# A change to a kernel

A Trainium2 kernel in Tile. Each change is traced through the code before it is run; then its result is given, and at the end why.

## The inputs

From the reference program:

~~~python
D_MODEL = 1024
BATCH = 1
SEQ = 256
DEPTH = 2
HEAD_DIM = 64
BLOCK = 128
DIFF_HEADS = 6
DIFF_QK_DIM = HEAD_DIM // 2
DIFF_V_DIM = HEAD_DIM
DIFF_WIDTH = DIFF_HEADS * DIFF_V_DIM
GMLP_GROUPS = 4
GMLP_GROUP_DIM = 64
GMLP_WIDTH = GMLP_GROUPS * GMLP_GROUP_DIM
CHUNK = 128
SWA_HEADS = 6
SWA_KV_HEADS = 2
SWA_GROUP = SWA_HEADS // SWA_KV_HEADS
SWA_WIDTH = SWA_HEADS * HEAD_DIM
WINDOW = 128
MIX_WIDTH = DIFF_WIDTH + GMLP_WIDTH + SWA_WIDTH
IN_SIZES = (DIFF_HEADS * 2 * DIFF_QK_DIM, DIFF_HEADS * 2 * DIFF_QK_DIM, DIFF_WIDTH,
            GMLP_WIDTH, GMLP_WIDTH,
            SWA_WIDTH, SWA_KV_HEADS * HEAD_DIM, SWA_KV_HEADS * HEAD_DIM)
IN_WIDTH = 384 + 384 + 384 + 256 + 256 + 384 + 128 + 128
D_FF = ((-(-8 * D_MODEL // 3) + 255) // 256) * 256
PLE_DIM = 256
N_ATTN_HEADS = DIFF_HEADS + SWA_HEADS
ALIBI_MAX_EXP = 8.0
EPS = 1e-6
NEG_INF = -1e30
GRID_W = 64
CTX_LEN = 256
N_MOD = 6
NORM_EPS = 1e-6
LN_EPS = 1e-5
A_WIDTH = 3 * D_MODEL // 4
A_HEAD_DIM = 64
def setup_inputs(seed=0):
    out = dict(first_inputs(seed))
    for name, value in second_inputs(seed + 1).items():
        if name != "x":
            out[name + "_2"] = value
    return out
def setup_inputs(seed=0):
    import zlib
    import numpy as np
    out = dict(_drawn_inputs(seed))
    spreads = {}
    factors = {'lam_q2': 6.922,
     'gmlp_ln_b': 4.791,
     'swa_sinks': 5.246,
     'g_ple_gate': 4.035,
     'ctx_2': 18.218,
     'c_ctx_2': 13.943,
     'l0_mod_b_2': 6.396,
     'l0_norm1_2': 8.0,
     'l0_w2_2': 64.0,
     'l0_a0_2': 8.0,
     'l0_a2_2': 8.0,
     'l0_k_k_2': 64.0,
     'l0_k_a_2': 8.0,
     'l0_lnx_g_2': 64.0,
     'l0_lnx_b_2': 64.0,
     'l0_norm2_2': 64.0,
     'l1_mod_b_2': 35.254,
     'l1_norm1_2': 64.0,
     'l1_q_norm_2': 64.0,
     'l1_k_norm_2': 64.0,
     'l1_dw_b_2': 200.0,
     'l1_cn_g_2': 200.0,
     'l1_cn_b_2': 200.0,
     'l1_norm2_2': 64.0,
     'norm_f_2': 21.856,
     'l0_w0_2': 8.0,
     'l0_pq_2': 5.933,
     'l0_sk1_2': 5.891,
     'l0_sk2_2': 5.916,
     'l0_pu_2': 7.067,
     'l0_pv_2': 5.769,
     'l1_mod_w_2': 3.025,
     'l1_w_in_2': 3.629,
     'l1_dw_w_2': 8.0,
     'l1_w_out_2': 3.601,
     'l1_pq_2': 5.638,
     'l1_sk1_2': 5.602,
     'l1_sk2_2': 5.706,
     'l1_pu_2': 6.71,
     'l1_pv_2': 5.676}
    for name, (base, spread) in spreads.items():
        noise = np.random.default_rng([zlib.crc32(name.encode()), seed]).standard_normal(out[name].shape)
        drawn = base * np.exp(spread * noise) if base else spread * noise
        out[name] = jnp.asarray(drawn.astype(out[name].dtype))
    for name, factor in factors.items():
        out[name] = (out[name] * factor).astype(out[name].dtype)
    return out
~~~

## The kernel

This version passes the check below. Parts that the changes do not touch are left out, as marked.

~~~python
import math
from contextlib import ExitStack
import numpy as np
import concourse.bass as bass
import concourse.tile as tile
from concourse import mybir
F = mybir.dt.float32
R = mybir.dt.float32r
BF = mybir.dt.bfloat16
I32 = mybir.dt.int32
U32 = mybir.dt.uint32
AF = mybir.ActivationFunctionType
OP = mybir.AluOpType
AX = mybir.AxisListType
PSUM = bass.MemoryType.PSUM
DRAM = bass.MemoryType.DRAM
D = 1024
T = 256
DFF = 2816
NFF = DFF // 128
EPS = 1e-6
# ... lines 22 to 24 left out
FILL = dict(pro0=0, att0=0, win0=0, ffn0=6, ple0="110", pro1="110", att1=4, win1=4, ffn1=2, ple1="110", shift="10",
            prep=12, chain=8, hid=1, gate=2, val="1110")
LAG = 2
PRI = 300
# ... lines 29 to 34 stand in the diff
PAT = dict(ffn0="vgv", ffn1="vgv", hid="gv", gate="vvg", val="vvg")
def pack_fm(w):
    k, n = w.shape
    return np.ascontiguousarray(w.reshape(k // 128, 128, n // 128, 128).transpose(2, 1, 0, 3))
# ... lines 39 to 46 left out
def prep(i):
# ... lines 48 to 50 left out
    for l in range(2):
        w = i["w_in"][l]
        aq, ak, av, bu, bv, cq, ck, cv = np.split(w, np.cumsum([384, 384, 384, 256, 256, 384, 128]), axis=1)
        cq = cq.reshape(D, 2, 3, 64).transpose(0, 2, 1, 3).reshape(D, 384)
# ... lines 55 to 59 left out
        a[f"wffi{l}"] = np.ascontiguousarray(np.stack([g, u], 1).reshape(2 * NFF, 128, 8, 128))
        a[f"wffo{l}"] = i["w_ffn_out"][l].reshape(NFF, 128, D)
# ... lines 62 to 64 left out
        a[f"gcol{l}"] = np.ascontiguousarray(
            np.stack([cols(i[n][l]) for n in ("g_pre_mix", "g_pre_ffn", "g_ple_gate")], 1))
        a[f"grow{l}"] = np.stack([i[n][l] for n in ("g_post_mix", "g_post_ffn", "g_ple_post")])
        a[f"lam{l}"] = np.stack([i[n][l] for n in ("lam_q1", "lam_q2", "lam_k1", "lam_k2")])
        a[f"gsub{l}"] = i["g_diff_sub"][l]
        a[f"lnw{l}"] = np.stack([i["gmlp_ln_g"][l], i["gmlp_ln_b"][l]])
# ... lines 71 to 73 left out
    a["ctx"] = i["ctx_2"][0]
    a["cT"] = np.ascontiguousarray(
        np.stack([i["c_2"][0], i["c_ctx_2"]]).reshape(2, 8, 128).transpose(2, 1, 0))
# ... lines 77 to 94 left out
        np.stack([cols(g(n)[d]) for n in ("w0", "a0") for d in range(2)], 1))
# ... lines 96 to 103 left out
    st = r_ < c_
# ... lines 105 to 111 left out
    sm = np.ones((128, T), np.float32)
# ... lines 113 to 139 left out
    dist = np.abs(q - np.arange(T)[None, None, :]).astype(np.float32)
    a["dist"] = np.ascontiguousarray(np.stack([dist, np.where(dist <= 128, dist, np.float32(1e32))], 1))
    return {k: np.ascontiguousarray(v, dtype=np.float32) for k, v in a.items()}
class K:
    def __init__(self, tc, A):
        self.tc, self.nc, self.A = tc, tc.nc, A
        self.es = ExitStack()
# ... lines 147 to 152 left out
        self.filler = self.mark = self.vmark = None
        self.nf = {}
        self.nC, self.lk = 4, None
        self.nA = 2
        self.spare, self.beside = None, {}
        self.flush, self.gbank = [], ()
        self.x = None
        self.sm = self.pool("small", 4)
        self.dram = self.es.enter_context(tc.tile_pool(name="dram", bufs=2, space=DRAM))
        self.ps = self.es.enter_context(tc.tile_pool(name="ps", bufs=1, space=PSUM))
        nc = self.nc
        self.ident = self.const.tile([128, 128], F, name="ident")
# ... lines 165 to 175 left out
    def pool(self, name, bufs, stack=None, side=None):
        return (stack or self.es).enter_context(
            self.tc.tile_pool(name=name, bufs=bufs, reuse_waits="tile", **({"side": side} if side else {})))
# ... lines 179 to 185 left out
    def hold(self):
        self.held = ExitStack()
        self.x = self.pool("held", 1, self.held, "right").tile([128, 2, D], F, name="held")
        return self.x
    def drop(self):
        self.held.close()
        self.x = None
# ... lines 193 to 199 left out
    def phase(self, name, side=None):
        k = self
        class P:
            def __enter__(s):
                s.es = ExitStack()
                s.old, k.act = k.act, k.pool(name, 1, s.es, side)
                return k.act
            def __exit__(s, *a):
                k.act = s.old
                s.es.close()
        return P()
    def engines(self, pat):
        self.pat, self.np = pat, 0
    def fill(self, kind):
        n = FILL[kind]
        if isinstance(n, str):
            self.nf[kind] = self.nf.get(kind, -1) + 1
            n = int(n[self.nf[kind] % len(n)])
        if n:
            self.steps(n)
# ... lines 220 to 223 left out
    def side(self, l, n):
        if l in self.beside:
            for _ in range(n):
                next(self.beside[l], None)
# ... lines 228 to 235 left out
    def bank(self, i):
        return self.ps.tile([128, 512], F, name=f"bank{i}", tag=f"bank{i}", bufs=1)
# ... lines 238 to 242 left out
    def psT(self):
        return self.cycle("T", 2, 2)
    def psC(self):
        return self.cycle("C", 4, self.nC)
# ... lines 247 to 254 left out
        return self.strm.tile([128, 1024], F, name="raw", tag="raw", bufs=self.nraw)
    def raw(self, src, shape):
        raw = self.rawt()
        n = int(np.prod(shape[1:]))
        self.wq.dma_start(raw[:, :n], src)
        return raw[:, :n].rearrange("p (a b) -> p a b", a=shape[1])
    def load(self, src, shape):
        nc = self.nc
        n = int(np.prod(shape[1:]))
        raw = self.strm.tile([128, 1024], F, name="raw", tag="raw", bufs=self.nraw)
        self.wq.dma_start(raw[:, :n], src)
        hi = self.strm.tile([128, 1024], R, name="whi", tag="whi", bufs=self.nsplit)
        lo = self.strm.tile([128, 1024], R, name="wlo", tag="wlo", bufs=self.nsplit)
        nc.scalar.copy(hi[:, :n], raw[:, :n])
        self.less(lo[:, :n], raw[:, :n], hi[:, :n], self.pat[self.np % len(self.pat)])
        self.np += 1
        if self.lk:
            self.fill(self.lk)
        if len(shape) == 3:
            return [t[:, :n].rearrange("p (a b) -> p a b", a=shape[1]) for t in (hi, lo)]
        return [hi[:, :n], lo[:, :n]]
# ... lines 276 to 278 left out
    def mm_cols(self, out, w, hT, start, stop, nk=8):
# ... lines 280 to 282 left out
    def mm_rows(self, acc, f, w, first, last):
        hs = [slice(h * 512, (h + 1) * 512) for h in range(2)]
        todo = [(acc[t][h], f[i][:, t * 128:(t + 1) * 128], w[0][:, hs[h]], first and i == 0, False)
                for t in range(2) for i in range(2) for h in range(2)]
        todo += [(acc[t][h], f[0][:, t * 128:(t + 1) * 128], w[1][:, hs[h]], False, last)
                 for t in range(2) for h in range(2)]
        self.mms(todo)
    def rsqrt(self, src, n, scale, eps, parts=128, pool=None):
        nc, v = self.nc, self.nc.vector
        pool = pool or self.sm
        t = pool.tile([128, 4, n], F, name=f"rs{n}", tag=f"rs{n}", bufs=2 if n < 64 else 1)
        a, h, y, w = (t[:parts, j] for j in range(4))
        v.tensor_scalar(a, src, float(scale), float(eps), op0=OP.mult, op1=OP.add)
        v.tensor_scalar(w.bitcast(I32), a.bitcast(I32), 1, None, op0=OP.logical_shift_right)
        v.tensor_scalar(y.bitcast(I32), w.bitcast(I32), -1.0, float(0x5F3759DF), op0=OP.mult, op1=OP.add)
        v.tensor_scalar(h, a, -0.5, None, op0=OP.mult)
        for _ in range(3):
            v.tensor_mul(w, y, y)
            v.tensor_mul(w, w, h)
            v.scalar_tensor_tensor(y, w, 1.5, y, op0=OP.add, op1=OP.mult)
        return y
# ... lines 304 to 306 left out
    def sumsq(self, src, acc, scr=None):
        if scr is None:
            scr = self.act.tile([128, D], BF, name="sqs", tag="sqs", bufs=1)
        n = src.shape[-1]
        self.nc.scalar.activation(scr[:, :n], src, AF.Square, accum_out=acc)
    def normT(self, x, mul, add=None, hT=None):
        nc = self.nc
        ss = self.sm.tile([128, 2], F, name="ss")
        for t in range(2):
            self.sumsq(x[:, t], ss[:, t:t + 1])
        r = self.rsqrt(ss, 2, 1.0 / D, EPS)
        xn = self.act.tile([128, 2, D], F, name="xn", tag="xn", bufs=1)
        for t in range(2):
# ... lines 320 to 325 stand in the diff
            hT = [self.act.tile([128, 8, T], R, name="hT" + s, tag="hT" + s, bufs=1) for s in "hl"]
        for k in range(nk):
            if k % 2 == 0:
                ps = self.psT()
            o = ps[:, (k % 2) * T:(k % 2 + 1) * T]
            for t in range(2):
                nc.tensor.transpose(o[:, t * 128:(t + 1) * 128], xn[:, t, k * 128:(k + 1) * 128], self.ident)
            self.split(o, hT, k0 + k, mul[:, k:k + 1] if mul is not None else None,
                       add[:, k:k + 1] if add is not None else None)
        return hT
    def split(self, o, hT, k, mul=None, add=None):
        nc = self.nc
        hi, lo = hT[0][:, k], hT[1][:, k]
        if add is not None:
            tmp = self.act.tile([128, T], F, name="spl", tag="spl", bufs=2)
            nc.vector.tensor_scalar(tmp, o, mul, add, op0=OP.mult, op1=OP.add)
            nc.scalar.copy(hi, tmp)
            nc.vector.tensor_sub(lo, tmp, hi)
        elif mul is not None:
            nc.scalar.activation(hi, o, AF.Copy, scale=mul)
            nc.vector.scalar_tensor_tensor(lo, o, mul, hi.bitcast(F), op0=OP.mult, op1=OP.subtract)
        else:
            nc.scalar.copy(hi, o)
            nc.vector.tensor_sub(lo, o, hi.bitcast(F))
    def fm(self, hT, w, m, nk=8):
        wp = self.load(w[m].rearrange("p a b -> p (a b)"), [128, nk, 128])
        ps = self.psA()
        o = ps[:, :T]
        self.mm_cols(o, wp, hT, True, True, nk)
        return o
    def tm(self, hT, w, n, nk=8):
        nch, kp, nc_ = w.shape[1], w.shape[3], w.shape[4]
        if nc_ == 512:
            out = [self.psC() for _ in range(2)]
        else:
            b = self.psC()
            out = [b[:, t * nc_:(t + 1) * nc_] for t in range(2)]
        for c in range(nch):
            wp = self.load(w[n, c].rearrange("p a b -> p (a b)"), [128, kp, nc_])
            todo = []
            for q in range(2):
                for j in range(kp):
                    k = c * kp + j
                    for t in range(2):
                        for i in range(2 - q):
                            todo.append((out[t], hT[i][:, k, t * 128:(t + 1) * 128], wp[q][:, j],
# ... lines 372 to 374 left out
    def bcast(self, src, n, name, bufs=1, pool=None, parts=128):
# ... lines 376 to 378 left out
    def add_normed(self, x, y, grow):
        nc = self.nc
        g = self.bcast(grow, D, "gbc", 1)
        for t in range(2):
            ss = self.sm.tile([128, 3], F, name="ss3")
            for h in range(2):
                self.sumsq(y[t][h], ss[:, h:h + 1])
            nc.vector.tensor_add(ss[:, 2:3], ss[:, 0:1], ss[:, 1:2])
            r = self.rsqrt(ss[:, 2:3], 1, 1.0 / D, EPS)
            for h in range(2):
                tmp = self.act.tile([128, 512], F, name="pn", tag="pn", bufs=2)
                nc.vector.scalar_tensor_tensor(tmp, y[t][h], r, g[:, h * 512:(h + 1) * 512], op0=OP.mult, op1=OP.mult)
                xs = x[:, t, h * 512:(h + 1) * 512]
                (nc.gpsimd if h else nc.vector).tensor_add(xs, xs, tmp)
# ... lines 393 to 395 left out
    def tiles8(self, name):
        return [self.act.tile([128, 8, T], R, name=name + s, tag="hT" + s, bufs=1) for s in "hl"]
    def normed(self, x, mul, add=None):
        hT = self.tiles8("hT")
# ... lines 400 to 411 stand in the diff
            yT = self.mix1(l, hT, p)
            self.nC = 4
            y = [[None, None], [None, None]]
            for n in range(2):
                o = self.tm(yT, A[f"wout{l}"], n)
                for t in range(2):
                    y[t][n] = o[t]
# ... lines 419 to 425 stand in the diff
            acc = [[self.psC() for _ in range(2)] for _ in range(2)]
            wi = A[f"wffi{l}"]
            def rows(m, f):
                self.mm_rows(acc, f, self.load(A[f"wffo{l}"][m], [128, 1024]), m == 0, m == NFF - 1)
            old = None
            for m in range(NFF):
                ps = self.psA()
                for j in range(2):
# ... lines 434 to 442 stand in the diff
                if m:
                    rows(m - 1, old)
                self.fill(f"ffn{l}")
                old = fs
# ... lines 447 to 455 stand in the diff
            nc.scalar.copy(pT[0], pr)
            v.tensor_sub(pT[1], pr, pT[0])
            e = p.tile([128, 2, D], F, name="e")
            for n in range(2):
                o = self.tm(pT, A[f"wpu{l}"], n, 2)
# ... lines 461 to 467 stand in the diff
                for t in range(2):
                    sg = p.tile([128, 512], F, name="sg", bufs=2)
                    nc.scalar.activation(sg, o[t], AF.Tanh, scale=0.5)
                    es_ = e[:, t, n * 512:(n + 1) * 512]
                    v.scalar_tensor_tensor(es_, sg, 1.0, es_, op0=OP.add, op1=OP.mult)
# ... lines 473 to 478 stand in the diff
        nc, A = self.nc, self.A
        lam_init = 0.8 - 0.6 * math.exp(-0.3 * l)
        dist = self.dist
# ... lines 482 to 505 left out
        def project(ms):
            for m in ms:
                o = self.fm(hT, A[f"win_f{l}"], m)
                sc = 32 ** -0.5 if m < 3 else 0.125 if 6 <= m < 9 else 1.0
                nc.scalar.activation(qk[:, m], o, AF.Copy, scale=sc)
# ... lines 511 to 513 left out
        for n, dst in ((0, vv), (1, uv)):
            o = self.tm(hT, A[f"win_t{l}"], n)
            for t in range(2):
                nc.scalar.copy(dst[:, t], o[t])
# ... lines 518 to 561 left out
        st = self.sm.tile([128, 2, 6], F, name="bst")
# ... lines 563 to 573 left out
        ps = self.psA()
# ... lines 575 to 583 left out
        for i in range(3):
            sc = p.tile([128, 2, 2, T], F, name="sc", bufs=3)
            hs = (i, 3 + i)
            for g in range(2):
# ... lines 588 to 592 left out
                nc.vector.scalar_tensor_tensor(sc[:, g], dist[:, 1], -SWA_SLOPES[hs[g]],
                                               ps.rearrange("p (t k) -> p t k", t=2), op0=OP.mult, op1=OP.add)
            mx = self.sm.tile([128, 4, 4], F, name="mx2")
# ... lines 596 to 611 left out
            for g in range(2):
                h = hs[g]
                j = h % 2
                self.fill(f"win{l}")
                self.side(l, SIDE[l])
# ... lines 617 to 620 left out
        self.side(l, 99)
        for i in range(3):
            self.split(av[i], yT, 5 + i)
        self.engines("vg")
        return yT
    def prT(self, pr, p):
        nc = self.nc
        ps = self.psT()
        for kt in range(2):
            for t in range(2):
                nc.tensor.transpose(ps[:, kt * T + t * 128:kt * T + (t + 1) * 128], pr[:, t, kt * 128:(kt + 1) * 128],
                                    self.ident)
# ... lines 633 to 650 stand in the diff
            ps = self.psT() if bank is None else self.bank(bank)
            for k in range(4):
                nc.tensor.matmul(ps[:, k * 128:(k + 1) * 128], col[:, h * 4 + k:h * 4 + k + 1].to_broadcast([128, 128]),
                                 self.ident, start=True, stop=True)
            nc.scalar.copy(out[:, h * 512:(h + 1) * 512], ps)
    def mods0(self):
# ... lines 657 to 664 left out
        nc.vector.tensor_reduce(self.msel, self.ident.rearrange("p (g c) -> p c g", g=4)[:, :2], axis=AX.X, op=OP.add)
        with self.phase("cond") as p:
# ... lines 667 to 669 left out
            nc.scalar.activation(th, c, AF.Tanh, scale=0.5)
            nc.vector.scalar_tensor_tensor(c, th, 1.0, c, op0=OP.add, op1=OP.mult)
            nc.vector.tensor_scalar(self.cond[:, :, :2], c, 0.5, None, op0=OP.mult)
    def mods(self, l, n0, n1, bank=None, tiles=4):
        nc = self.nc
        for n in range(n0, n1):
            ps = self.psA() if bank is None else self.bank(bank)
            for ch in range(4):
                w = self.raw(self.A[f"modw{l}"][n, ch].rearrange("p a b -> p (a b)"), [128, 2, 512])
                for j in range(2):
                    k = 2 * ch + j
                    g = 32 * (k % tiles)
                    nc.tensor.matmul(ps[g:g + 32], self.cond[:, k], w[:, j], start=k < tiles, stop=k >= 8 - tiles,
                                     tile_position=(0, g), skip_group_check=True)
                if ch < 3:
                    yield
            if self.spare:
                row = self.spare.tile([128, D], F, name="h", tag="ha")[:, :512]
            else:
                row = self.strm.tile([128, 512], F, name="mrow", bufs=1)
            r = 32 * tiles
            nc.scalar.copy(row[:r], ps[:r])
            pt = self.psT() if bank is None else self.bank(bank)
            for k in range(4):
                nc.tensor.matmul(pt[:, 2 * k:2 * k + 2], row[:r, k * 128:(k + 1) * 128], self.msel[:r], start=True, stop=True)
            nc.vector.tensor_tensor(self.modc[l][:, 4 * n:4 * n + 4], pt[:, :8].rearrange("p (k c) -> p k c", c=2),
                                    self.modb[:, l, 4 * n:4 * n + 4][:, :, None].to_broadcast([128, 4, 2]), op=OP.add)
            yield
# ... lines 698 to 710 left out
    def peer(self, l, src, dst):
        mul, add = self.modcols(l, 0, 1)
        nc, A, v = self.nc, self.A, self.nc.vector
        NA = 64
        tok = lambda t: t.rearrange("(t p) d -> p t d", p=128)
        with ExitStack() as es:
# ... lines 717 to 774 left out
            acc = [[self.psC() for _ in range(2)] for _ in range(2)]
# ... lines 776 to 796 left out
    def peer_h(self, l, hT, e):
        ps = self.psA()
        for j in range(2):
            wp = self.load(self.A[f"pu{l}"][e + j].rearrange("p a b -> p (a b)"), [128, 8, 128])
# ... lines 801 to 803 left out
        nc, A = self.nc, self.A
# ... lines 805 to 822 left out
    def select(self, s, p, res):
# ... lines 824 to 851 left out
        sm = p.tile([128, 2, 8], F, name="smx")
# ... lines 853 to 885 left out
    def ctx_front(self, l, src, p, q, bank):
        nc, v, A = self.nc, self.nc.vector, self.A
        dram = lambda n, sh: self.dram.tile(sh, F, name=n, bufs=1)
        S = [q.tile([128, 16, 128], F, name=f"s{t}") for t in range(2)]
        self.cg = dict(src=src, h=dram("cH", [T, D]), g=dram("cG", [128, D]), S=S)
        mul, add = self.modcols(l, 1, 1)
        x = [p.tile([128, D], F, name="row", tag="row", bufs=3) for _ in range(2)]
        ss = self.sm.tile([128, 2], F, name="ss")
        for t in range(2):
            nc.sync.dma_start(x[t], src[t * 128:(t + 1) * 128])
            self.sumsq(x[t], ss[:, t:t + 1], p.tile([128, D], F, name="h", tag="ha"))
        r = self.rsqrt(ss, 2, 1.0 / D, EPS)
        for t in range(2):
            v.tensor_scalar(x[t], x[t], r[:, t:t + 1], None, op0=OP.mult)
        yield
        hT = q.tile([128, 8, T], F, name="hT", tag="mid")
        for k in range(8):
            ps = self.bank(bank)
            for t in range(2):
                nc.tensor.transpose(ps[:, t * 128:(t + 1) * 128], x[t][:, k * 128:(k + 1) * 128], self.ident)
            v.tensor_scalar(hT[:, k], ps[:, :T], mul[:, k:k + 1], add[:, k:k + 1], op0=OP.mult, op1=OP.add)
            for t in range(2):
                nc.tensor.transpose(ps[:, 256 + t * 128:384 + t * 128], hT[:, k, t * 128:(t + 1) * 128], self.ident)
                nc.scalar.copy(x[t][:, k * 128:(k + 1) * 128], ps[:, 256 + t * 128:384 + t * 128])
            yield
        for t in range(2):
            nc.sync.dma_start(self.cg["h"][t * 128:(t + 1) * 128], x[t])
        g = p.tile([128, D], F, name="row", tag="row", bufs=3)
        self.rowb(self.modcols(l, 1, 1, True), g, bank)
        nc.sync.dma_start(self.cg["g"], g)
        for m in range(16):
            w = self.raw(A[f"pq{l}"][m].rearrange("p a b -> p (a b)"), [128, 8, 128])
            sk = q.tile([128, 128], F, name="sk", bufs=2)
            nc.sync.dma_start(sk, A[f"sk{l}"][:, m])
            ps = self.bank(bank)
            for k in range(8):
                nc.tensor.matmul(ps[:, :T], w[:, k], hT[:, k], start=(k == 0), stop=(k == 7))
            qm = q.tile([128, T], F, name="qm", bufs=2)
            nc.scalar.copy(qm, ps[:, :T])
            for t in range(2):
                nc.tensor.matmul(ps[:, 256 + t * 128:384 + t * 128], qm[:, t * 128:(t + 1) * 128], sk, start=True, stop=True)
            for t in range(2):
                nc.scalar.copy(S[t][:, m], ps[:, 256 + t * 128:384 + t * 128])
            yield
    def ctx_experts(self, l, dst, p, q):
        nc, v, A = self.nc, self.nc.vector, self.A
# ... lines 932 to 947 left out
        for t in range(2):
# ... lines 949 to 964 left out
            acc = p.tile([128, D], F, name="acc", tag="ha")
# ... lines 966 to 1025 left out
    def zeros(self):
        with self.phase("zero") as p:
            z = p.tile([64, 16, 64], F, name="z")
            self.nc.gpsimd.memset(z, 0.0)
            for t in sum(self.xd, []):
                self.nc.sync.dma_start(t[:, :64].rearrange("i s t -> s i t"), z)
    def blocks(self, t):
        return bass.AP(tensor=t.tensor, offset=t.offset, ap=[[65 * 16, 64], [64, 16], [1, 16]])
    def shifted(self, hT, m, z):
        nc, v, sh = self.nc, self.nc.vector, self.sh
        o = self.fm(hT, self.A["w0in"], m)
        nc.scalar.activation(z, o, AF.Copy, scale=sh[:, 2, m:m + 1])
        v.scalar_tensor_tensor(z[:, 1:], o[:, :T - 1], sh[:, 0, m:m + 1], z[:, 1:], op0=OP.mult, op1=OP.add)
        v.scalar_tensor_tensor(z[:, :T - 1], o[:, 1:], sh[:, 1, m:m + 1], z[:, :T - 1], op0=OP.mult, op1=OP.add)
    def mix0(self, src, dst, which, last):
        mul, add = self.modcols(0, which, 0)
        nc, A, v = self.nc, self.A, self.nc.vector
        with ExitStack() as es:
            zp = self.pool("z", 1, es)
            yf = zp.tile([128, 2, T], F, name="yf")
            z = [zp.tile([128, 6, T], F, name="zg", tag="zg", bufs=3) for _ in range(3)]
            xx = zp.tile([128, 3, T], F, name="zx")
            with self.phase("m0n", "right") as p:
                hT = [p.tile([128, 8, T], R, name="hT" + s) for s in "hl"]
                self.normT(self.fetch(src, p), mul, add, hT)
                if last:
                    self.lk = "shift"
# ... lines 1053 to 1056 left out
                nc.scalar.activation(xx[:, 0], xx[:, 0], AF.Tanh)
                nc.scalar.activation(xx[:, 2], xx[:, 2], AF.Tanh, scale=0.5)
# ... lines 1059 to 1063 left out
                self.lk = None
            if last:
                self.drop()
            self.stream(False)
            with ExitStack() as es2:
# ... lines 1069 to 1075 stand in the diff
                        if not last:
                            self.side(2, MS[0])
                        self.rwkv_prep(st, i, *terms, wp)
                        if not last:
                            self.side(2, MS[1])
                        if old and i == 0:
                            self.rwkv_inverse(old, wp)
                    self.rwkv_blocks(st, wp)
                    if g == 1:
                        y = zp.tile([128, 6, T], F, name="y6", tag="zg", bufs=3)
                    if g == 2:
                        self.rwkv_inverse(st, wp)
                    if old:
                        self.rwkv_chain(old, last, y, wp)
                    old = st
                self.rwkv_chain(old, last, y, wp)
            self.lend()
            self.nA = 2
            self.stream(True, 2 if last else 3)
            x = self.hold() if last else None
            with self.phase("m0o", "right" if last else "left") as p:
                x = x or p.tile([128, 2, D], F, name="xm")
                nc.sync.dma_start(x, src.rearrange("(t p) d -> p t d", p=128))
                yT = [p.tile([128, 8, T], R, name="yT" + s) for s in "hl"]
# ... lines 1100 to 1102 left out
                nc.sync.dma_start(dst.rearrange("(t p) d -> p t d", p=128), x)
    def fourier(self, hT, y, p):
        nc, A = self.nc, self.A
        fT = p.tile([128, 2, T], F, name="zf")
        for m in range(2):
            nc.scalar.copy(fT[:, m], self.fm(hT, A["w0in"], 21 + m))
        cs = p.tile([128, 256], F, name="dftc")
        nc.gpsimd.dma_start(cs, A["dftc"])
# ... lines 1111 to 1113 left out
        for t in range(2):
            ps = self.psA()
            for f in range(2):
                nc.tensor.matmul(ps[:, f * 256:(f + 1) * 256], fT[:, f, t * 128:(t + 1) * 128], cs, start=True, stop=True)
            nc.scalar.copy(pf[:, t].rearrange("p f c -> p (f c)"), ps)
        for f in range(2):
            ps = self.psA()
            n = 0
            for t in range(2):
                for q in range(2):
# ... lines 1124 to 1132 stand in the diff
        st["gt"] = p.tile([128, 2, 2, 128], F, name="gt", bufs=2)
        st["ln"] = p.tile([128, 2, 256], F, name="ln")
        for j in range(2):
            src = self.A["lnx"][j]
            nc.sync.dma_start(st["ln"][:, j], bass.AP(tensor=src.tensor, offset=src.offset + g * 256, ap=[[0, 128], [1, 256]]))
        st["L"] = p.tile([128, 16, 16], F, name="L")
        return st
# ... lines 1140 to 1146 stand in the diff
        pr = p.tile([128, 64], F, name="prod")
        for j in range(15):
            n, m = j + 1, 15 - j
            t = pr[:, :n * m].rearrange("p (a b) -> p a b", b=m)
# ... lines 1151 to 1153 left out
        nc.scalar.copy(XS[:, 1], X.rearrange("p a b -> p b a"))
        st["XB"], st["YB"] = [], []
        for i in range(2):
# ... lines 1157 to 1159 left out
            for w in range(2):
                nc.sync.dma_start(self.blocks(xd[w]), XS[64 * i:64 * i + 64, 1 - w])
# ... lines 1162 to 1169 left out
    def rwkv_terms(self, st, i, z, xx, p):
        nc, v, A, cc = self.nc, self.nc.vector, self.A, self.cc
# ... lines 1172 to 1180 left out
        sg = p.tile([128, 2, 2, T], F, name="sg")
        for d in range(2):
# ... lines 1183 to 1186 left out
            for q in range(2):
                nc.scalar.activation(sg[:, q, d], ps[:, q * T:(q + 1) * T], AF.Tanh, bias=cc[:, 2 * q + d, f:f + 1], scale=0.5)
        v.tensor_scalar(sg[:, 0], sg[:, 0], 1.0, None, op0=OP.add)
        v.tensor_scalar(sg[:, 1], sg[:, 1], -0.5, -0.5, op0=OP.mult, op1=OP.add)
        sq = p.tile([128, T], F, name="sq", tag="sq", bufs=2)
        nc.scalar.activation(sq, zk, AF.Square, scale=cc[:, 4, f:f + 1])
        ps = self.psT()
# ... lines 1194 to 1198 left out
        ps = self.psT()
        for t in range(2):
            for h in range(2):
                nc.tensor.matmul(ps[h * 64:(h + 1) * 64, t * 128:(t + 1) * 128],
                                 inv[:, 2 * t + h:2 * t + h + 1].to_broadcast([128, 64]), self.ident,
# ... lines 1204 to 1206 left out
        cs = p.tile([128, 2, 2, T], F, name="cs")
        for d in range(2):
            rev = slice(None, None, -1) if d else slice(None)
            v.tensor_tensor_scan(cs[:, 0, d, rev], self.smask, sg[:, 0, d, rev], 0.0, op0=OP.mult, op1=OP.add)
        v.tensor_sub(cs[:, 1], cs[:, 0], sg[:, 0])
        P = p.tile([128, 3, 2, T], F, name="P")
# ... lines 1213 to 1219 stand in the diff
        v.tensor_tensor(t1[:, 0], t1[:, 0], b2(zk), op=OP.mult)
        kd = p.tile([128, T], F, name="kd", tag="sq", bufs=2)
        nc.gpsimd.tensor_add(kd, t1[:, 0, 0], t1[:, 0, 1])
        v.scalar_tensor_tensor(kd, kd, cc[:, 6, f:f + 1], zr, op0=OP.mult, op1=OP.mult)
        ps = self.psT()
        for t in range(2):
            nc.tensor.transpose(ps[:, t * 128:(t + 1) * 128], zv[:, t * 128:(t + 1) * 128], self.ident)
# ... lines 1227 to 1232 left out
        ps = self.psT()
        for t in range(2):
            nc.tensor.matmul(ps[:, t * 128:(t + 1) * 128], xx[:, 2, t * 128:(t + 1) * 128], g2, start=True, stop=True)
        nc.scalar.copy(st["gt"][:, :, i], ps[:, :T].rearrange("p (t d) -> p t d", t=2))
        return zr, zv, kkn, P, t1, sg[:, 1]
    def rwkv_prep(self, st, i, zr, zv, kkn, P, t1, nag, p):
        nc, v = self.nc, self.nc.vector
        c4 = lambda t: t.rearrange("p (c t) -> p c t", c=4)
        PC = p.tile([128, 2, 4], F, name="PC", bufs=4)
        for d in range(2):
            v.tensor_copy(PC[:, d], P[:, 0, d, (0 if d else 63)::64])
        AR = p.tile([128, 2, 512], F, name="AR", bufs=4)
        BK = p.tile([128, 2, 4, 128], F, name="BK")
        for d in range(2):
            rev = slice(None, None, -1) if d else slice(None)
            v.tensor_mul(BK[:, d, :, :64][:, :, rev], c4(t1[:, 1, d]), c4(nag[:, d]))
            self.vmark = v.tensor_mul(BK[:, d, :, 64:][:, :, rev], c4(t1[:, 0, d]), c4(P[:, 1, d])).ins
            a4 = AR[:, d].rearrange("p (q y t) -> p q y t", q=2, y=4)
            v.tensor_mul(a4[:, :, 1:3][:, :, :, rev], kkn.rearrange("p (q y t) -> p q y t", q=2, y=2),
                         P[:, 2, d].rearrange("p (q y t) -> p q y t", q=2, y=2))
            v.tensor_mul(a4[:, :, 0:4:3], zr.rearrange("p (q y t) -> p q y t", q=2, y=2),
# ... lines 1254 to 1260 stand in the diff
                ps = self.psA()
                for c in range(4):
                    nc.tensor.matmul(ps[:, c * 128:(c + 1) * 128], BK[b:b + 64, d, c], AR[b:b + 64, d, c * 128:(c + 1) * 128],
                                     start=True, stop=True, tile_position=(b, 0))
                i0 = d * 8 + h * 4
                for par in range(2):
                    nc.scalar.copy(LD[:, i0 + par:i0 + 4:2], ps.rearrange("p (c t) -> p c t", c=4)[:64, par::2, tac(par)])
                v.tensor_mul(M2[:, i0:i0 + 4].rearrange("p (q y) t -> p q (y t)", q=2),
                             ps.rearrange("p (q y) -> p q y", q=2),
                             self.cm[:, d].rearrange("p y t -> p (y t)")[:, None, :].to_broadcast([128, 2, 256]))
        ud = self.dram.tile([16, 65, 64], F, name="ud")
        nc.sync.dma_start(ud[:, :64].rearrange("i s t -> s i t"), LD)
        nc.sync.dma_start(st["L"][64 * i:64 * i + 64], self.blocks(ud))
        BKt = p.tile([128, 2, 4, 128], F, name="BKt", bufs=4)
        vr = p.tile([128, T], F, name="vr", tag="sq", bufs=2)
        nc.gpsimd.tensor_copy(c4(vr)[:, :, ::-1], c4(zv))
        BP = p.tile([128, 2, 4, 128], F, name="BP", tag="cs")
        for d in range(2):
            self.mark = nc.gpsimd.tensor_tensor(BP[:, d], BK[:, d], PC[:, d][:, :, None].to_broadcast([128, 4, 128]), op=OP.mult).ins
        for d in range(2):
            ps = self.psT()
            for c in range(4):
                nc.tensor.transpose(ps[:, c * 128:(c + 1) * 128], BP[:, d, c], self.ident)
            nc.scalar.copy(BKt[:, d].rearrange("p c t -> p (c t)"), ps)
            ps = self.psT()
            for c in range(4):
                nc.tensor.matmul(ps[64:, c * 128:(c + 1) * 128], (vr if d else zv)[:, c * 64:(c + 1) * 64], self.ident,
                                 start=True, stop=True, tile_position=(0, 64))
            nc.scalar.copy(st["SAV"][64:, d, :, i], ps[64:].rearrange("p (c t) -> p c t", c=4))
        for n, t in (("AR", AR), ("M2", M2), ("PC", PC), ("BKt", BKt)):
            st[n].append(t)
    def rwkv_inverse(self, st, p):
# ... lines 1293 to 1295 left out
        st["Y"] = [p.tile([128, 8, 64], F, name="Y0", bufs=4) for _ in range(2)]
        NB = [p.tile([128, 8, 64], F, name="NB", bufs=2) for _ in range(2)]
        for j in range(2):
            M2p = st["M2"][j].rearrange("p (i y) t -> p i y t", y=2)
            ps = self.psT()
# ... lines 1301 to 1304 left out
            nc.scalar.copy(NB[j], ps.rearrange("p (i t) -> p i t", i=8))
        for it in range(3):
            for j in range(2):
                YB, Y = st["YB"][j], st["Y"][j]
                Yc = Y if it else YB
                ps = self.psT()
# ... lines 1311 to 1313 left out
                                     start=True, stop=True, tile_position=(pb, pb))
                v.tensor_add(Y, YB, ps.rearrange("p (i t) -> p i t", i=8))
    def rwkv_chain(self, st, last, yfm, p):
        nc, v = self.nc, self.nc.vector
# ... lines 1318 to 1324 stand in the diff
        fh = [(i, h) for i in range(2) for h in range(2)]
        for step in range(4):
            self.fill("chain")
            if not last:
                self.side(2, MS[2])
            Sb = self.bank(6)
            for d in range(2):
# ... lines 1332 to 1334 left out
                Rb = self.bank(4 + d)
                Yb, Ub = Rb[:64, 256:], Sb[:, d * 256:(d + 1) * 256]
                k = dict(stop=True, skip_group_check=True)
                m = lambda i, h: M2[i][:, d * 8 + h * 4 + c]
                for i in range(2):
                    mm(Rb[:, i * 128:(i + 1) * 128], st["AR"][i][:, d, c * 128:(c + 1) * 128], self.S[:, d, 2 * g + i],
# ... lines 1341 to 1345 left out
                nc.scalar.copy(rhs[pb:pb + 64], Rb[pb:pb + 64, :256])
# ... lines 1347 to 1349 left out
                nc.scalar.copy(SAV[:64, d, c], Yb.rearrange("p (i t) -> p i t", i=2))
                if not (last and step == 3):
                    for i, h in fh:
                        mm(Ub[hs[h], sl[i][h]], st["BKt"][i][:, d, c, hs[h]],
                           SAV[:, d, c, i, hs[h]], start=True, tile_position=(0, 64 * h), **k)
                    for i, h in fh:
                        S = self.S[hs[h], d, 2 * g + i, hs[h]]
                        v.scalar_tensor_tensor(S, S, PC[i][hs[h], d, c:c + 1], Ub[hs[h], sl[i][h]],
# ... lines 1358 to 1385 left out
        ps = self.psT()
# ... lines 1387 to 1390 left out
    def headnorm(self, q, n, gains, p):
        nc, v = self.nc, self.nc.vector
        ss = p.tile([128, 2 * n], F, name=f"hss{n}")
# ... lines 1394 to 1403 left out
    def mix2(self, src, ctx, dst):
        mx, mc, gate = self.modcols(1, 0, 0), self.modcols(1, 1, 0), self.modcols(1, 0, 0, True)
        nc, A, v = self.nc, self.A, self.nc.vector
        tok = lambda t: t.rearrange("(t p) d -> p t d", p=128)
        with self.phase("mix2") as p:
# ... lines 1409 to 1412 left out
            hT = [p.tile([128, 8, T], R, name="hT" + s) for s in "hl"]
# ... lines 1414 to 1450 left out
            for i in range(2):
                o = self.fm(hT, A["w1u"], i)
                g = self.fm(hT, A["w1u"], 2 + i)
                sg = p.tile([128, T], F, name="sg", bufs=2)
# ... lines 1455 to 1459 left out
            for t in range(2):
                xs = qk[:, t].rearrange("p h (a c d) -> p h a c d", a=2, c=2)
                os_ = qr[:, t].rearrange("p h (a c d) -> p h a c d", a=2, c=2)
                x1, x2, o1, o2 = xs[:, :, :, 0], xs[:, :, :, 1], os_[:, :, :, 0], os_[:, :, :, 1]
# ... lines 1464 to 1532 left out
            r = self.rsqrt(mv[:, :, 1], 2, 1.0, 1e-5)
# ... lines 1534 to 1541 left out
            nc.sync.dma_start(tok(dst), x)
    def final(self, src, out):
        nc = self.nc
        with self.phase("final") as p:
            x = p.tile([128, 2, D], F, name="x")
            nc.sync.dma_start(x, src.rearrange("(t p) d -> p t d", p=128))
            g = self.bcast(self.A["normf"], D, "gbc", 1)
            ss = self.sm.tile([128, 2], F, name="ss")
            for t in range(2):
                self.sumsq(x[:, t], ss[:, t:t + 1])
            r = self.rsqrt(ss, 2, 1.0 / D, EPS)
            o = p.tile([128, 2, D], F, name="o")
# ... lines 1554 to 1556 left out
    def add_gated(self, x, yT, w, gate, p):
        nc = self.nc
        gb = p.tile([128, D], F, name="gb")
# ... lines 1560 to 1568 left out
    def __init__(self, t):
        self.t = t
    def __getitem__(self, i):
        return self.t[i[1] // 4][(i[0], i[1] % 4) + tuple(i[2:])]
# ... lines 1573 to 1597 stand in the diff
    k.s0es.close()
    k.peer(0, x2, x3)
    k.steps(1000)
    gat.close()
    k.mix2(x3, c2, x4)
    k.peer(1, x4, x5)
    k.final(x5, out)
    k.stream(False)
    k.es.close()
def kernel(**inputs):
# ... lines 1608 to 1610 left out
    arrays, A = {}, {}
    for name, a in prep(inputs).items():
        arrays[f"in_{name}_dram"] = a
        A[name] = nc.dram_tensor(f"in_{name}_dram", a.shape, mybir.dt.from_np(a.dtype), kind="ExternalInput").ap()
    out = nc.dram_tensor("out_0_dram", (T, D), F, kind="ExternalOutput").ap()
# ... lines 1616 to 1618 left out
    return r.results[0]["out_0_dram"].reshape(1, T, D)
~~~

## The check

Each version is built for the chip and then run in the instruction-level simulator with its race detector on. The run must end, and the outputs must be finite and agree with the reference within bounds. A version can fail by a data race, a semaphore race, a deadlock, NaN or inf, wrong values, a read of memory that it has not written, or a refusal by the build. The simulator fills memory that was never written with NaN and refuses most reads of bytes that still belong to an earlier tile. Tile gives a tile its slot at its first write; tiles of one tag take their slots in the order in which the code first writes them, while other ready work may be reordered; a deadlock over slots is found when the kernel is built.

## Change 1, to the kernel above

~~~diff
--- before.py
+++ after.py
@@ -29,6 +29,8 @@
 M1 = 8
 T1 = 2
 SM = (8, 8)
+SF = (2, 2)
+M0 = 0
 SIDE = (6, 6)
 GB = (7,)
 MS = [3, 3, 2]
@@ -320,6 +322,23 @@
             nc.vector.tensor_scalar(xn[:, t], x[:, t], r[:, t:t + 1], None, op0=OP.mult)
         self.transT(xn, mul, add, hT=hT)
         return xn
+    def normF(self, x, mul, hT):
+        nc = self.nc
+        with self.phase("nrm") as p:
+            ss = self.sm.tile([128, 2], F, name="ss")
+            for t in range(2):
+                self.sumsq(x[:, t], ss[:, t:t + 1])
+            r = self.rsqrt(ss, 2, 1.0 / D, EPS)
+            xn = p.tile([128, 2, D], F, name="xn")
+            for t in range(2):
+                nc.vector.tensor_scalar(xn[:, t], x[:, t], r[:, t:t + 1], None, op0=OP.mult)
+            for k in range(8):
+                if k % 2 == 0:
+                    ps = self.psT()
+                o = ps[:, (k % 2) * T:(k % 2 + 1) * T]
+                for t in range(2):
+                    nc.tensor.transpose(o[:, t * 128:(t + 1) * 128], xn[:, t, k * 128:(k + 1) * 128], self.ident)
+                nc.scalar.activation(hT[:, k], o, AF.Copy, scale=mul[:, k:k + 1])
     def transT(self, xn, mul=None, add=None, k0=0, hT=None, nk=8):
         nc = self.nc
         if hT is None:
@@ -400,12 +419,12 @@
         with self.phase("nrm"):
             self.normT(x, mul, add, hT)
         return hT
-    def first_layer(self, l, x):
-        nc, A, v = self.nc, self.A, self.nc.vector
-        gcol = self.sm.tile([128, 3, 8], F, name="gcol", bufs=2)
-        nc.gpsimd.dma_start(gcol, A[f"gcol{l}"])
+    def mixing(self, l, x):
+        nc, A = self.nc, self.A
+        self.gcol = self.sm.tile([128, 3, 8], F, name="gcol", bufs=2)
+        nc.gpsimd.dma_start(self.gcol, A[f"gcol{l}"])
         self.lk = f"pro{l}"
-        hT = self.normed(x, gcol[:, 0])
+        hT = self.normed(x, self.gcol[:, 0])
         with ExitStack() as es:
             p = self.pool(f"mix{l}", 1, es)
             self.nC = 3
@@ -419,7 +438,14 @@
             self.lk = None
             self.side(3, SM[0])
             self.add_normed(x, y, A[f"grow{l}"][0])
-        hT = self.normed(x, gcol[:, 1])
+    def swiglu(self, ps, f):
+        v = self.nc.vector
+        self.nc.scalar.activation(f, ps[:, :T], AF.Tanh, scale=0.5)
+        v.scalar_tensor_tensor(f, f, 1.0, ps[:, :T], op0=OP.add, op1=OP.mult)
+        v.scalar_tensor_tensor(f, ps[:, T:], 0.5, f, op0=OP.mult, op1=OP.mult)
+    def ffn(self, l, x):
+        nc, A, v = self.nc, self.A, self.nc.vector
+        hT = self.normed(x, self.gcol[:, 1])
         with ExitStack() as es:
             p = self.pool(f"ffn{l}", 1, es)
             self.engines(PAT[f"ffn{l}"])
@@ -434,9 +460,7 @@
                     wp = self.load(wi[2 * m + j].rearrange("p a b -> p (a b)"), [128, 8, 128])
                     self.mm_cols(ps[:, j * T:(j + 1) * T], wp, hT, j == 0, True)
                 f = p.tile([128, T], F, name="f", bufs=2)
-                nc.scalar.activation(f, ps[:, :T], AF.Tanh, scale=0.5)
-                v.scalar_tensor_tensor(f, f, 1.0, ps[:, :T], op0=OP.add, op1=OP.mult)
-                v.scalar_tensor_tensor(f, ps[:, T:], 0.5, f, op0=OP.mult, op1=OP.mult)
+                self.swiglu(ps, f)
                 fs = [p.tile([128, T], R, name="f" + s, bufs=2) for s in "hl"]
                 nc.scalar.copy(fs[0], f)
                 v.tensor_sub(fs[1], f, fs[0])
@@ -447,9 +471,46 @@
             rows(NFF - 1, old)
             self.engines("vg")
             self.add_normed(x, acc, A[f"grow{l}"][1])
-            self.lk = f"ple{l}"
+    def ffn_in(self, l, hT, p, bank):
+        nc = self.nc
+        self.fd = self.dram.tile([NFF, 128, T], F, name="fd", bufs=1)
+        for m in range(NFF):
+            ps = self.bank(bank)
+            for j in range(2):
+                w = self.raw(self.A[f"wffi{l}"][2 * m + j].rearrange("p a b -> p (a b)"), [128, 8, 128])
+                for k in range(8):
+                    nc.tensor.matmul(ps[:, j * T:(j + 1) * T], w[:, k], hT[:, k], start=j == 0 and k == 0, stop=k == 7,
+                                     skip_group_check=True)
+                if j == 0:
+                    yield
+            f = p.tile([128, D], F, name="h", tag="ha")[:, :T]
+            self.swiglu(ps, f)
+            nc.sync.dma_start(self.fd[m], f)
+            yield
+    def ffn_out(self, l, x):
+        nc, A, v = self.nc, self.A, self.nc.vector
+        with ExitStack() as es:
+            p = self.pool(f"ffo{l}", 1, es)
+            self.engines(PAT[f"ffn{l}"])
+            acc = [[self.psC() for _ in range(2)] for _ in range(2)]
+            for m in range(0, NFF, 2):
+                f = p.tile([128, 2, T], F, name="f", bufs=3)
+                nc.sync.dma_start(f, self.fd[m:m + 2].rearrange("m p t -> p m t"))
+                fs = [p.tile([128, 2, T], R, name="f" + s, bufs=2) for s in "hl"]
+                nc.scalar.copy(fs[0], f)
+                v.tensor_sub(fs[1], f, fs[0])
+                for j in range(2):
+                    self.mm_rows(acc, [w[:, j] for w in fs], self.load(A[f"wffo{l}"][m + j], [128, 1024]),
+                                 m + j == 0, m + j == NFF - 1)
+                    self.side(4, SF[0])
+                    self.fill(f"ffn{l}")
+            self.engines("vg")
+            self.add_normed(x, acc, A[f"grow{l}"][1])
+    def ple(self, l, x):
+        nc, A, v = self.nc, self.A, self.nc.vector
         with ExitStack() as es:
             p = self.pool(f"ple{l}", 1, es)
+            self.lk = f"ple{l}"
             pr = p.tile([128, 2, T], F, name="pr")
             nc.gpsimd.dma_start(pr, A[f"pT{l}"])
             pT = [p.tile([128, 2, T], R, name="pT" + s) for s in "hl"]
@@ -461,7 +522,8 @@
                 for t in range(2):
                     nc.scalar.activation(e[:, t, n * 512:(n + 1) * 512], o[t], AF.Copy, scale=0.5)
             self.side(3, SM[1] - SM[1] // 2)
-            hT = self.normed(x, gcol[:, 2])
+            self.side(4, SF[1])
+            hT = self.normed(x, self.gcol[:, 2])
             y = [[None, None], [None, None]]
             for n in range(2):
                 o = self.tm(hT, A[f"wpg{l}"], n)
@@ -473,6 +535,7 @@
                     y[t][n] = es_
                 if n == 0:
                     self.side(3, SM[1] // 2)
+                    self.side(4, SF[1])
             self.lk = None
             self.add_normed(x, y, A[f"grow{l}"][2])
     def mix1(self, l, hT, p):
@@ -633,18 +696,9 @@
         aT = p.tile([128, 2, T], F, name="aT", bufs=3)
         nc.scalar.copy(aT.rearrange("p a b -> p (a b)"), ps)
         return aT
-    def first_block(self, dst, layers=2):
-        nc = self.nc
-        with ExitStack() as es:
-            p = self.pool("dist", 1, es)
-            x = self.x
-            nc.sync.dma_start(x, self.A["x"].rearrange("(t p) d -> p t d", p=128))
-            self.dist = p.tile([128, 2, 2, T], F, name="dist")
-            nc.gpsimd.dma_start(self.dist, self.A["dist"])
-            for l in range(layers):
-                with self.phase(f"act{l}"):
-                    self.first_layer(l, x)
-            nc.sync.dma_start(dst.rearrange("(t p) d -> p t d", p=128), x)
+    def distances(self, stack):
+        self.dist = self.pool("dist", 1, stack).tile([128, 2, 2, T], F, name="dist")
+        self.nc.gpsimd.dma_start(self.dist, self.A["dist"])
     def rowb(self, col, out, bank=None):
         nc = self.nc
         for h in range(2):
@@ -1069,7 +1123,7 @@
                 wp = self.pool("w", 1, es2)
                 old = None
                 for g in range(3):
-                    st = self.rwkv_start(g, wp)
+                    st = self.rwkv_start(g, last, wp)
                     for i in range(2):
                         self.fill("prep")
                         terms = self.rwkv_terms(st, i, z[g], xx, wp)
@@ -1124,9 +1178,9 @@
                     nc.tensor.matmul(ps[:, :T], pf[:, t, f, q * 128:(q + 1) * 128], ct[:, t, q], start=(n == 0), stop=(n == 3))
                     n += 1
             nc.scalar.copy(y[:, f], ps[:, :T])
-    def rwkv_start(self, g, p):
+    def rwkv_start(self, g, last, p):
         nc = self.nc
-        st = dict(g=g, AR=[], BKt=[], M2=[], PC=[])
+        st = dict(g=g, last=last, AR=[], BKt=[], M2=[], PC=[])
         st["SAV"] = p.tile([128, 2, 4, 2, 128], F, name="SAV", bufs=2)
         nc.gpsimd.memset(st["SAV"][:64], 0.0)
         st["bv"] = p.tile([128, 2, 2, 128], F, name="bv", bufs=2)
@@ -1140,7 +1194,7 @@
     def rwkv_blocks(self, st, p):
         nc, g, L = self.nc, st["g"], st["L"]
         e = nc.vector
-        XS = p.tile([128, 2, 16, 16], F, name="XS")
+        XS = p.tile([128, 2, 16, 16], F, name="XS", tag="XS" if st["last"] else "cs")
         X = XS[:, 0]
         e.memset(X, 0.0)
         e.memset(X.rearrange("p a b -> p (a b)")[:, ::17], 1.0)
@@ -1213,7 +1267,7 @@
         nc.scalar.activation(P[:, 2], cs[:, 1], AF.Exp, scale=-E2)
         nc.scalar.activation(P[:, 1], cs[:, 0], AF.Exp, scale=E2)
         nc.scalar.activation(P[:, 0], cs[:, 0], AF.Exp, scale=-E2)
-        t1 = p.tile([128, 2, 2, T], F, name="t1")
+        t1 = p.tile([128, 2, 2, T], F, name="t1", tag="t1" if st["last"] else "cs")
         b2 = lambda t: t[:, None, :].to_broadcast([128, 2, T])
         v.tensor_tensor(t1[:, 1], P[:, 1], b2(kkn), op=OP.mult)
         v.tensor_scalar(t1[:, 0], sg[:, 1], cc[:, 8, f:f + 1], cc[:, 7, f:f + 1], op0=OP.mult, op1=OP.add)
@@ -1254,7 +1308,7 @@
                          P[:, 0, d].rearrange("p (q y t) -> p q y t", q=2, y=2))
         tac = lambda par: slice(64, 128) if par == 0 else slice(0, 64)
         M2 = p.tile([128, 16, 128], F, name="M2", bufs=4)
-        LD = p.tile([64, 16, 64], F, name="LD", tag="t1")
+        LD = p.tile([64, 16, 64], F, name="LD", tag="t1" if st["last"] else "sg")
         for d in range(2):
             for h in range(2):
                 b = 64 * h
@@ -1318,7 +1372,7 @@
         mm = nc.tensor.matmul
         g, M2, SAV, PC = st["g"], st["M2"], st["SAV"], st["PC"]
         Y = st["Y"]
-        y = p.tile([128, 2, 2, 128], F, name="y", bufs=2)
+        y = p.tile([128, 2, 2, 128], F, name="y", bufs=2 if last else 1)
         seen = set()
         hs = [slice(h * 64, (h + 1) * 64) for h in range(2)]
         sl = [[slice(i * 128 + h * 64, i * 128 + h * 64 + 64) for h in range(2)] for i in range(2)]
@@ -1573,25 +1627,51 @@
 def body(tc, A, out):
     k = K(tc, A)
     D_ = lambda n: k.dram.tile([T, D], F, name=n, bufs=1)
-    c1, c2, x1, x2, x3, x4, x5 = (D_(n) for n in ("c1", "c2", "x1", "x2", "x3", "x4", "x5"))
+    c1, c2, xa, x1, x2, x3, x4, x5 = (D_(n) for n in ("c1", "c2", "xa", "x1", "x2", "x3", "x4", "x5"))
+    tok = lambda t: t.rearrange("(t p) d -> p t d", p=128)
     k.mods0()
     gat = ExitStack()
     gp = k.pool("gat", 1, gat)
     k.state0()
-    for _ in k.mods(0, 0, 4):
-        pass
     k.spare = gp
-    k.beside[2], k.beside[3] = (_ for g in (k.mods(0, 4, 12, 7, 1), k.mods(1, 0, M1, 7, T1)) for _ in g), k.mods(1, M1, 12, 1)
-    k.zeros()
-    k.mix0(A["ctx"], c1, 1, False)
-    k.side(2, 99)
+    k.beside[0] = (_ for g in (k.mods(0, 0, 12, 7), k.mods(1, 0, M0, 7)) for _ in g)
+    k.beside[2] = k.mods(1, M0, M1, 7, T1)
+    k.beside[3] = k.mods(1, M1, 12, 1)
+    x = k.hold()
+    k.nc.sync.dma_start(x, tok(A["x"]))
+    with ExitStack() as ffa:
+        fp = k.pool("ffa", 1, ffa)
+        hF = fp.tile([128, 8, T], F, name="hF")
+        with ExitStack() as es:
+            k.distances(es)
+            with k.phase("act0"):
+                k.mixing(0, x)
+                k.normF(x, k.gcol[:, 1], hF)
+            k.nc.sync.dma_start(tok(xa), x)
+        k.side(0, 999)
+        k.zeros()
+        k.drop()
+        k.beside[2] = (_ for g in (k.ffn_in(0, hF, gp, 7), k.mods(1, M0, M1, 7, T1)) for _ in g)
+        k.mix0(A["ctx"], c1, 1, False)
+        k.side(2, 999)
     k.spare = None
-    k.hold()
+    x = k.hold()
+    k.nc.sync.dma_start(x, tok(xa))
     ctk = ExitStack()
     q = k.pool("ctk", 1, ctk, "right")
-    k.beside[0] = k.ctx_front(0, c1, gp, q, 7)
+    k.beside[4] = k.ctx_front(0, c1, gp, q, 0)
     k.filler = k.ctx_experts(0, c2, gp, q)
-    k.first_block(x1)
+    with k.phase("act0"):
+        k.ffn_out(0, x)
+        k.ple(0, x)
+    k.side(4, 999)
+    with ExitStack() as es:
+        k.distances(es)
+        with k.phase("act1"):
+            k.mixing(1, x)
+            k.ffn(1, x)
+            k.ple(1, x)
+    k.nc.sync.dma_start(tok(x1), x)
     k.side(3, 99)
     ctk.close()
     k.mix0(x1, x2, 0, True)
~~~

### Trace

1. Hunks in order.
 - Constants: `SF = (2, 2)` and `M0 = 0`.
 - `normF`: phase "nrm", `xn` 8 KiB, psT banks, writes fp32 `hF`.
 - `first_layer` becomes `mixing`, `ffn`, `ple`; `gcol` becomes `self.gcol`; `swiglu` is factored out.
 - `ffn_in`: a generator with one bank, `raw` weights, a "ha" tile and DRAM `fd`.
 - `ffn_out`: reads `fd`, four psC banks, `side(4, SF[0])`, then `fill`.
 - `ple`: two `side(4, SF[1])` calls.
 - `first_block` goes; `distances` comes.
 - `rwkv_*`: in the non-last pass `t1` and `XS` take tag "cs", `LD` takes tag "sg", `y` has one buffer.
 - `body`: new order. `ctx_front` moves from `beside[0]`, bank 7, to `beside[4]`, bank 0. `filler` is still `ctx_experts`.

2. Tag "cs", one slot, non-last pass. The order per `i` is `cs`, `t1`, `BP`; after both, `XS`. `cs` is last read in print by the three Exp activations, before `v.tensor_tensor(t1[:, 1], ...)`. `t1` is last read by the `BK` muls, before `BP`. `BP` is last read by the transposes before `BKt`, ahead of the next `cs` or `XS`. Sizes are 4, 4, 4 and 2 KiB. No tile is needed after its successor's first write in the printed lines.

3. Tag "sg": `sg[:, 1]` is returned as `nag` and last read at `c4(nag[:, d])`. `LD` is first written after that, by `nc.scalar.copy(LD[...])`, once a matmul has used `BK`. Both are 4 KiB per partition. `y` is one tile per chain; chains follow each other in code, and the next `y` waits for the previous one.

4. Space beside mix0. `hF` costs 8·256·4 = 8192 bytes. Saved in the non-last pass: tag `t1` 4096, `XS` 2·256·4 = 2048, one `y` 512·4 = 2048; sum 8192. While pool `w` is open, the growth is exactly cancelled. The remaining total cannot be formed from the printed lines.

5. `normF` and `ffn_in` values. `scale=mul[:, k:k + 1]` is a `[128, 1]` operand read from SBUF and `o` is in PSUM, legal for ScalarE. In `ffn_in` only `j == 0 and k == 0` has start. Does `j = 1` accumulate onto stale columns? The Trainium skill's PSUM page states that a first matmul clears the bits of the whole 2 KiB bank on the written quadrants. The matmul `j=1, k=0` therefore overwrites columns 256..511 and the rest add. `swiglu` has one PSUM input per VectorE instruction. Sound.

6. Does the bank 7 tile stay held into a psC use? `beside[0]` is `mods(0, 0, 12, 7)`: 12·4 = 48 yields, plus `mods(1, 0, 0)` with none. The `self.side` calls in `mix1` end it before `self.nC = 4`. In mix0, `beside[2]` has 22·2 + 8·4 = 76 steps. The printed calls make 6·(3+3) + 3·4·2 = 60, which is 44 + 16, the end of the fourth `n`, so no bank is half used. `side(2, 999)` takes the other 16.

7. `beside[3]`: `SM[0] = 8` steps finish two `n`, then 4 and 4 in `ple` finish two more. Bank 1 is free at each stop.

8. `fd`: `[22, 128, 256]`, all 22 slabs written before `ffn_out` reads `fd[m:m + 2]`. It is a DRAM tile, so the dependency is tracked. `xa` is written by `tok(xa)` before the drop and reloaded into the second `held` tile. Start at `m + j == 0`, `last` at 21. Fine.

9. Who writes what `ctx_experts` reads, and when? `ctx_front` makes `S` and `self.cg = dict(src=src, h=..., g=..., S=S)`. Its steps: the first `next` does the norm; `next` 2 to 9 do k = 0..7; `next` 10 sends `cg["h"]` and `cg["g"]` and does m = 0; `next` 25 does m = 15, writing the last block of `S`. One more `next` merely ends it.

10. In the old order `beside[0]` was `ctx_front`, closed by the `self.side` calls in `mix1` of layer 0. Before that, `pro0=0, att0=0, win0=0` kept the filler off. The first nonzero fill was `ffn0=6`, after all of `S`, `h` and `g` had been written. That ordering came from the code order alone.

11. Now run `ffn_out(0, x)`. At m = 0, j = 0, `self.side(4, 2)` does the norm and k = 0. Then `self.fill("ffn0")` calls `self.steps(6)` on `ctx_experts`. `FILL` is untouched, so `ffn0` is still 6. At that point `S` has no write, and neither `cg["h"]` nor `cg["g"]` has one. After five calls `ctx_front` has done 10 steps while 24 filler steps went in the first four. After twelve calls, 24 front steps and 72 filler steps, so `S[t][:, 15]` is still missing. The thirteenth call writes it.

12. Could a line close this? The body of `steps` and lines 932 to 947 of `ctx_experts` are left out, so a guard cannot be excluded. The printed code hands over only through `self.cg`, which exists after the very first `next`; so no missing attribute stops the early steps. The diff adds no waiting condition and does not zero `ffn0`. The old order needed no guard. The expert stage's inputs are `S`, `h` and `g`, and `select(self, s, p, res)` must have scores to choose experts at all.

13. Would dependency tracking repair it? Tile orders accesses as the code issues them. A read traced before the write is ordered in front of it, so the later write does not feed it. The read then meets a tile with no write: NaN fill or an unowned slot. `side(4, 999)` after `ple` comes too late.

14. A second effect of the same interleaving: the front holds two of three "row" tiles in `gp` and `hT` of tag "mid" in `q` across its yields. If the expert stage uses those tags between them, a slot cycle is possible. Its uses are in left-out lines; only `acc` with tag "ha" is visible, and the front uses "ha" only before its first yield. This remains a possibility only.

15. The rest: `distances` is called before each `mixing`; `self.gcol` is written per layer before its reads; held, ctk, ffa and gat nest in order. Nothing further.

16. Weighing: the tag changes, `ffn_in` and the bank counts hold. The one fault is order: the filler starts at the first `ffn_out` trip with only two steps of `ctx_front` done, while scores and the DRAM copy are unwritten. It does not depend on the schedule, only on an unseen guard being absent. The forecast is a read of never-written memory; a slot deadlock in the build is the second possibility.

Verdict before the run: it reads memory that it has not written, or goes out of bounds (chance of passing: 17 in 100).

### Result

The version read memory that it had not written, or went out of bounds.

~~~text
RuntimeError: Attempt to read data for sbuf tensor s0_5898 (id: 690) accessed memory that's potentially conflicting with
  - AR_3666 (line 1298, 
~~~

## Trying a fix

Step 11 found this fault. The refused read is of `s0_5898`, the `S[0]` of `ctx_front` before its copies; its bytes still belong to `AR_3666` from mix0. The number 1298 stands on that `AR` line, where the message is cut. The filler must start after the front.

~~~diff
--- before.py
+++ after.py
@@ -23,5 +23,5 @@
 DIFF_SLOPES = SLOPES[6:]
 SWA_SLOPES = SLOPES[:6]
-FILL = dict(pro0=0, att0=0, win0=0, ffn0=6, ple0="110", pro1="110", att1=4, win1=4, ffn1=2, ple1="110", shift="10",
+FILL = dict(pro0=0, att0=0, win0=0, ffn0=14, ple0="110", pro1="110", att1=4, win1=4, ffn1=2, ple1="110", shift="10",
             prep=12, chain=8, hid=1, gate=2, val="1110")
 LAG = 2
@@ -1660,6 +1660,8 @@
     ctk = ExitStack()
     q = k.pool("ctk", 1, ctk, "right")
-    k.beside[4] = k.ctx_front(0, c1, gp, q, 0)
-    k.filler = k.ctx_experts(0, c2, gp, q)
+    def front():
+        yield from k.ctx_front(0, c1, gp, q, 0)
+        k.filler = k.ctx_experts(0, c2, gp, q)
+    k.beside[4] = front()
     with k.phase("act0"):
         k.ffn_out(0, x)
~~~

The 26th `next` ends the front and installs the filler, inside the thirteenth trip of `ffn_out`. Ten fills of 14 then give 140 steps against the former 132, so the experts should be no less advanced at `ctk.close()`. The context `mix0` already calls `fill` with `filler` unset. Left-out stages may still clash over tags or banks, or a later fault may show; a pass is somewhat likelier than not. Chance of passing: 70 in 100.

The patched version passed the check.

The pass bears out the order: the filler now starts once the front has ended. The patch cures the fault and gives up the filler steps beside the first twelve `ffn_out` calls. Raising `ffn0` to 14 rests on a guess at how far `ctx_experts` must be before `ctk.close()`; no run tested it alone. Calling `k.side(4, 999)` before `ffn_out` should also mend the order, without the new overlap; that was not run. The patched version was not run on a chip.

## Why change 1 failed

Tile orders a read only after writes already issued in the code, so a consumer generator may not take a step that reads a tile before its producer has issued the writes which that step needs. In the passing kernel the `self.side` calls in `mix1` drained `ctx_front` before the first nonzero fill.

On a chip nothing would hold the read back either: leftover bytes would serve as scores (not run).

The trace in hindsight. The forecast was right. Steps 9 to 11 decided it, and their counts hold: 25 yielding front steps, two done at the first filler call, `S` complete at the thirteenth `side` call. The result settles step 12, which rested on left-out lines: no guard stops `ctx_experts`. It also settles step 13's two alternatives: bytes of an earlier tile, not NaN fill. The slot cycle of step 14 is ruled out for the failing version: a deadlock over slots is found when the kernel is built, and this one reached the simulator. The patched version does not have that interleaving, because the filler starts after the front ends.

To carry over. When a generator that produces tiles is moved to a later or slower schedule, count its steps against the steps of the consuming generator that read those tiles. Where those steps are not shown, let the producer finish its writes before the consumer's first step.
